# A change to a kernel

A Trainium2 kernel in raw Bass. Each change is traced through the code before it is run; then its result is given, and at the end why.

## The inputs

From the reference program:

~~~python
D_MODEL = 1024
BATCH = 1
SEQ = 512
DEPTH = 2
GRID_W = 64
CTX_LEN = 256
HEAD_DIM = 64
ATT_HEADS = (D_MODEL // 2) // HEAD_DIM
ATT_KV_HEADS = ATT_HEADS // 4
ATT_GROUP = ATT_HEADS // ATT_KV_HEADS
ATT_WIDTH = ATT_HEADS * HEAD_DIM
KV_WIDTH = ATT_KV_HEADS * HEAD_DIM
WINDOW = 128
BLOCK = 128
ROPE_BASE = 10000.0
RWKV_HEADS = (D_MODEL // 2) // HEAD_DIM
RWKV_WIDTH = RWKV_HEADS * HEAD_DIM
DECAY_LORA = 64
ICLR_LORA = 64
GATE_LORA = 128
MLP_HIDDEN = 4 * D_MODEL
N_EVEN = (DEPTH + 1) // 2
N_ODD = DEPTH // 2
NORM_EPS = 1e-6
GN_EPS = 64e-5
ATT_SPLITS = (ATT_WIDTH, KV_WIDTH, KV_WIDTH)
RWKV_SPLITS = (RWKV_WIDTH, RWKV_WIDTH, RWKV_WIDTH, DECAY_LORA, DECAY_LORA, ICLR_LORA, ICLR_LORA, GATE_LORA)
ATT_IN_WIDTH = ATT_WIDTH + 2 * KV_WIDTH
RWKV_IN_WIDTH = 3 * RWKV_WIDTH + 2 * DECAY_LORA + 2 * ICLR_LORA + GATE_LORA
AB_IN_WIDTH = ATT_IN_WIDTH + RWKV_IN_WIDTH
MIX_WIDTH = ATT_WIDTH + RWKV_WIDTH
F32 = jnp.float32
_drawn_inputs = setup_inputs
def setup_inputs(seed: int = 0) -> dict:
    key = jax.random.key(seed)
    ks = jax.random.split(key, 26)
    D = D_MODEL
    def nrm(k, shape, s):
        return jax.random.normal(k, shape, F32) * s
    return {
        'x': nrm(ks[0], (BATCH, SEQ, D), 1.0),
        'c': nrm(ks[1], (BATCH, D), 1.0),
        'ctx': nrm(ks[2], (BATCH, CTX_LEN, D), 1.0),
        'c_ctx': nrm(ks[3], (D,), 1.0),
        'mod_w': nrm(ks[4], (DEPTH, D, 6 * D), 0.5 * D ** -0.5),
        'mod_b': nrm(ks[5], (DEPTH, 6 * D), 0.02),
        'norm_g': 1.0 + nrm(ks[6], (DEPTH, 4, D), 0.02),
        'mlp_w1': nrm(ks[7], (DEPTH, D, MLP_HIDDEN), D ** -0.5),
        'mlp_w2': nrm(ks[8], (DEPTH, MLP_HIDDEN, D), MLP_HIDDEN ** -0.5),
        'ab_w_in': nrm(ks[9], (N_EVEN, D, AB_IN_WIDTH), D ** -0.5),
        'ab_w_out': nrm(ks[10], (N_EVEN, MIX_WIDTH, D), MIX_WIDTH ** -0.5),
        'att_sink': nrm(ks[11], (N_EVEN, ATT_HEADS), 0.5),
        'rwkv_mu': jax.random.uniform(ks[12], (N_EVEN, RWKV_IN_WIDTH), F32, 0.0, 1.0),
        'rwkv_w0': nrm(ks[13], (N_EVEN, 2, RWKV_WIDTH), 0.5),
        'rwkv_w2': nrm(ks[14], (N_EVEN, 2, DECAY_LORA, RWKV_WIDTH), 0.5 * DECAY_LORA ** -0.5),
        'rwkv_a0': nrm(ks[15], (N_EVEN, 2, RWKV_WIDTH), 0.5),
        'rwkv_a2': nrm(ks[16], (N_EVEN, 2, ICLR_LORA, RWKV_WIDTH), 0.5 * ICLR_LORA ** -0.5),
        'rwkv_g2': nrm(ks[17], (N_EVEN, GATE_LORA, RWKV_WIDTH), GATE_LORA ** -0.5),
        'rwkv_kk': 0.85 + nrm(ks[18], (N_EVEN, RWKV_WIDTH), 0.05),
        'rwkv_ka': 1.0 + nrm(ks[19], (N_EVEN, RWKV_WIDTH), 0.05),
        'rwkv_rk': nrm(ks[20], (N_EVEN, RWKV_HEADS, HEAD_DIM), 0.1),
        'rwkv_ln_w': 1.0 + nrm(ks[21], (N_EVEN, RWKV_WIDTH), 0.02),
        'rwkv_ln_b': nrm(ks[22], (N_EVEN, RWKV_WIDTH), 0.02),
        'conv_w_in': nrm(ks[23], (N_ODD, D, 3 * D), D ** -0.5),
        'conv_w': nrm(ks[24], (N_ODD, 3, D), 3.0 ** -0.5),
        'conv_w_out': nrm(ks[25], (N_ODD, D, D), D ** -0.5),
    }
def setup_inputs(seed=0):
    import zlib
    import numpy as np
    out = dict(_drawn_inputs(seed))
    spreads = {}
    factors = {'norm_g': 2.715,
     'att_sink': 64.0,
     'rwkv_w2': 2.894,
     'rwkv_kk': 61.21,
     'rwkv_ka': 2.758,
     'rwkv_ln_w': 38.814,
     'rwkv_ln_b': 34.924}
    for name, (base, spread) in spreads.items():
        noise = np.random.default_rng([zlib.crc32(name.encode()), seed]).standard_normal(out[name].shape)
        drawn = base * np.exp(spread * noise) if base else spread * noise
        out[name] = __import__('jax').numpy.asarray(drawn.astype(out[name].dtype))
    for name, factor in factors.items():
        out[name] = (out[name] * factor).astype(out[name].dtype)
    return out
~~~

## The kernel

This version passes the check below. Parts that the changes do not touch are left out, as marked.

~~~python
_PRM = [("modb0", 48), ("modb1", 48), ("g00", 8), ("g01", 8), ("g02", 8), ("g03", 8), ("g10", 8), ("g11", 8),
        ("g12", 8), ("g13", 8), ("mu", 15), ("w0", 8), ("a0", 8), ("kk", 4), ("ka", 4), ("rk", 4), ("lnw", 4),
        ("lnb", 4), ("cw", 24), ("sink", 8), ("c", 16)]
_CST = [("ident", 128), ("ones", 128), ("onesh", 128), ("scan", 768), ("nupper", 64), ("upper_eq", 64), ("nlvl1", 64),
        ("eye64", 64), ("lvl", 5 * 64), ("fold", 2)]
_CSA = [("rot", 128), ("cos", 512), ("sin", 512), ("band_lo", 128), ("band_hi", 128)]
def _columns(table):
    at, out = 0, {}
    for name, n in table:
        out[name] = (at, n)
        at += n
    return out, at
# ... lines 13 to 34 left out
def build(nc, A):
# ... lines 36 to 40 left out
    MUL, ADD, SUB, MAX, MIN = ALU.mult, ALU.add, ALU.subtract, ALU.max, ALU.min
    P = 128
    T = A["x"].shape[2]
    C = A["ctx"].shape[2]
    KT = A["x"].shape[1]
    N = C + T
    D = KT * P
    EPS, GN_EPS = 1e-6, 64e-5
    DECAY = 0.6065306597126334
    HD = 64
    PAIRS = 4
    Q = 64
    G = 2 * N // P
    GD = N // P
    GC = C // P
    NBLK = A["w"].shape[0]
    S_IN, S_MOD, S_OUT, S_MLP0, S_CIN, S_COUT, S_MLP1 = 0, 11, 35, 39, 71, 83, 87
# ... lines 58 to 61 left out
    csa_at, NCSA = _columns(_CSA)
# ... lines 63 to 67 left out
    def sb(stack, name, shape, dt=F32):
        return stack.enter_context(nc.sbuf_tensor(own(name), shape, dt))
    until_rwkv, until_mlp = ExitStack(), ExitStack()
    signals = {until_rwkv: [], until_mlp: [], top: []}
    def sems(stack, *names):
        out = [stack.enter_context(nc.semaphore(own(n))) for n in names]
        signals[stack] += out
        return out
# ... lines 76 to 78 left out
    class Chain:
        def __init__(self, eng, sem):
            self.eng, self.sem, self.n = eng, sem, 0
        def __call__(self, ins):
            self.n += 1
            ins.then_inc(self.sem, 1)
            self.eng.wait_ge(self.sem, self.n)
# ... lines 86 to 89 left out
    raw = [sb(top, f"raw{s}", [P, KT, 256]) for s in range(2)]
# ... lines 91 to 96 left out
    def bank(i, lo=0, hi=512):
        return psum[i // 2][:, (i % 2) * 512 + lo:(i % 2) * 512 + hi]
    def K(name, lo=0, hi=None):
        a, n = cst_at[name]
        return cst[:, a + lo:a + (n if hi is None else hi)]
# ... lines 102 to 104 left out
    def R(name, lo=0, hi=None):
        a, n = prm_at[name]
        return prm[:, a + lo:a + (n if hi is None else hi)]
    raw_loaded = sems(top, "raw_loaded0", "raw_loaded1")
    hi_ready = sems(top, "hi_ready0", "hi_ready1")
    split_ready = sems(top, "split_ready0", "split_ready1")
    mod_used = sems(top, "mod_used0", "mod_used1")
    tile_done = [sems(top, f"tile_done{s}0", f"tile_done{s}1") for s in range(2)]
    tile_free = [sems(top, f"tile_free{s}0", f"tile_free{s}1") for s in range(2)]
    def is_mod(n):
        return S_MOD <= n < S_OUT
    def nth(n):
        return sum(is_mod(m) == is_mod(n) for m in range(n % 2, n + 1, 2))
    def keep_warm(n, out, width=512):
        for _ in range(n):
            nc.tensor.matmul(out[:, 0:width], K("ones"), cst[:, 0:width], start=True, stop=True)
    TG = T // P
# ... lines 122 to 130 left out
    def sp_load(sp, n, up=0):
        sp.dma_start(raw[n % 2][:].rearrange("p k m -> p (k m)"), A["w"][n + up]).then_inc(raw_loaded[n % 2], 16)
    def sp_next(sp, n, up=0):
# ... lines 134 to 169 left out
    qT, rT = yb[:, 0:PAIRS, :], yb[:, PAIRS:KT, :]
    attT = qT
    kk2 = sb(mix, "kk2", [P, 2, PAIRS, N])
    kT, kkT = kk2[:, 0], kk2[:, 1]
    mixed_in = sb(mix, "mixed_in", [P, (PAIRS + 2) * N + T])
    vT = mixed_in[:, 0:PAIRS * N].rearrange("p (a n) -> p a n", n=N)
    lora = mixed_in[:, PAIRS * N:(PAIRS + 2) * N].rearrange("p (a n) -> p a n", n=N)
    gT = mixed_in[:, (PAIRS + 2) * N:]
    lw = sb(mix, "lw", [P, PAIRS, 2, P])
    att_in = ExitStack()
    att_buf = sb(att_in, "att_buf", [P, NCSA + 2 * N])
# ... lines 181 to 198 left out
        S = sems(until_rwkv, "const_in", "x_in", "cst_in", "csig", "cs_ready", "eps_ready", "early_used", "rows_ready", "folded",
                 "mod_ready", "sq_ready", "sq_used", "acc_ready", "ssum_done", "total_ready", "root_ready", "inv_ready",
                 "rst_done", "hf_ready", "hs_ready", "hhi_ready", "h_even", "h_odd", "dve_chain")
# ... lines 202 to 210 left out
            def _(sp):
                sp.dma_start(prm[:], A["prm"]).then_inc(const_in, 16)
                for n in range(EARLY - 1):
                    sp.dma_start(early[n], A["wm0"][n]).then_inc(early_in[n], 16)
                sp.wait_ge(early_used, 1)
                sp_load(sp, S_IN)
                sp.wait_ge(early_used, 2)
                sp.dma_start(early[EARLY - 1], A["wm0"][EARLY - 1]).then_inc(early_in[EARLY - 1], 16)
                sp.wait_ge(early_used, EARLY)
                sp_load(sp, S_IN + 1)
                sp_next(sp, S_IN)
# ... lines 222 to 349 left out
            def _(pool):
                pool_lo(pool, S_IN, W)
                for k in range(1, KT, 2):
                    pool.wait_ge(hhi_ready, k + 1)
                    nc.gpsimd.tensor_tensor(hT[1][:, k], hf[k % 4], hT[0][:, k].bitcast(F32), SUB)\
                        .then_inc(h_odd, 1)
                pool_lo(pool, S_IN + 1, W)
    xs = x[:].rearrange("p k t -> p (k t)")
# ... lines 358 to 363 stand in the diff
        nb = sb(st, "nb", [P, N + 2])
# ... lines 365 to 372 stand in the diff
            + [(vT[:, i, :], 0) for i in range(4)] + [(lora[:, i, :], 0) for i in range(2)] + [(gT[:], C)]
        mixed_tiles = [4, 5, 6, 7] + list(range(10, 21))
        NB = S_MOD - S_IN
# ... lines 376 to 379 left out
        with nc.Block() as block:
            @block.sync
            def _(sp):
# ... lines 383 to 389 stand in the diff
                sp.wait_ge(roped, PAIRS + 1)
                sp.wait_ge(tile_free[0][0], nth(S_IN + 4))
                for lo, hi in ((0, HD), (HD, P)):
                    sp.dma_start(key_swap[lo:hi], key_rot[P - hi:P - lo]).then_inc(swap_in, 16)
                sp.wait_ge(swap_in, 32)
                sp.wait_ge(later_in, 16 * PAIRS)
            @block.tensor
            def _(pe):
                def in_turn(n, tiles, spans):
                    s = n % 2
                    pe.wait_ge(split_ready[s], nth(n))
                    for m in range(tiles):
                        pe.wait_ge(tile_free[(n - 1) % 2][m], nth(n - 1))
                        for k in range(KT):
                            for w, e in ((0, 0), (0, 1), (1, 0)):
                                for lo, hi in spans:
# ... lines 406 to 412 stand in the diff
                    for g in range(GD):
# ... lines 414 to 417 left out
                    last.then_inc(kspread, 1)
                for n in range(S_IN + 1, S_MOD):
# ... lines 420 to 442 left out
                    if n == SUM_AT:
                        for p in range(PAIRS):
                            pe.wait_ge(ksq_ready, p + 1)
                            for g in range(GD):
                                at = 2 * (p * GD + g)
# ... lines 448 to 456 left out
            def _(pool):
                with pool.Fori(0, (NB - 3) // 2) as turn:
                    up = 2 * turn
                    for j in range(2):
                        pool_lo(pool, S_IN + 2 + j, W, up)
# ... lines 462 to 467 stand in the diff
                        nc.scalar.activation(kinv[:].rearrange("p g h -> p (g h)"), ksum, ACT.Sqrt).then_inc(kroot_ready, 1)
                    for m in range(2):
                        t = 2 * (n - S_IN) + m
# ... lines 471 to 476 stand in the diff
                        if t not in mixed_tiles:
# ... lines 478 to 480 left out
                        else:
# ... lines 482 to 490 left out
                            for lo, hi in segs:
                                i = nc.scalar.activation(d[:, lo - first:hi - first], acc(n, m, lo, hi), ACT.Copy,
                                                         scale=mus[:, 0, j:j + 1])
# ... lines 494 to 505 left out
            def _(dve):
# ... lines 507 to 518 left out
                for j in range(15):
# ... lines 520 to 535 left out
                    if m or j == 14:
# ... lines 537 to 543 left out
                        if n == SUM_AT:
# ... lines 545 to 547 left out
                            nc.vector.reciprocal(flat, flat).then_inc(kinv_ready, 1)
                        if n in INV_AT:
                            for p in range(2 * INV_AT.index(n), 2 * INV_AT.index(n) + 2):
                                dve.wait_ge(kspread, p + 1)
                                nc.vector.scalar_tensor_tensor(kkT[:, p, :], kT[:, p, :], R("kk", p, p + 1),
# ... lines 553 to 562 stand in the diff
        s_done, banded, max_ready, exp_ready, pt_done, pt_ready, o_done, o_ready, ot_done, dve_chain = S
        units = [(i, b, h) for i in range(PAIRS) for b in range(NQ) for h in range(2)]
        NU = len(units)
        def keys(b):
            return [j for j in (b - 1, b, b + 1) if 0 <= j < NQ]
        def width(u):
            return (2 + len(keys(units[u][1]))) * P
        def transposed_at(u, c):
            return bank(4 + u % 2, c * P, (c + 1) * P) if c < 4 else bank(6 + u % 2, 0, P)
# ... lines 572 to 579 stand in the diff
                    act.wait_ge(max_ready, u + 1)
                    if u >= 2:
# ... lines 582 to 584 left out
                    nc.scalar.activation(pr[u % 2][:, 0:width(u)], psum[u % 2][:, 0:width(u)], ACT.Exp,
                                         bias=nmx[:, e:e + 1], scale=HD ** -0.5,
                                         accum_out=rs[:, e:e + 1]).then_inc(exp_ready, 1)
                    nc.scalar.activation(es[:, e:e + 1], R("sink", 2 * i + h, 2 * i + h + 1), ACT.Exp,
                                         bias=nmx[:, e:e + 1], scale=1.0).then_inc(exp_ready, 1)
# ... lines 590 to 599 left out
                for u in range(NU + 1):
                    if u < NU:
# ... lines 602 to 608 stand in the diff
                def scores(u):
                    i, b, h = units[u]
# ... lines 611 to 616 left out
                    at = C + js[0] * P
# ... lines 618 to 663 left out
            def _(dve):
                link = Chain(dve, dve_chain)
                bands = [0]
                def maximum(u):
# ... lines 668 to 676 left out
                            bands[0] += 1
                    dve.wait_ge(banded, bands[0])
# ... lines 679 to 684 stand in the diff
                    link(nc.vector.tensor_tensor(den[:, e:e + 1], rs[:, e:e + 1], es[:, e:e + 1], ADD))
                    link(nc.vector.reciprocal(den[:, e:e + 1], den[:, e:e + 1]))
                def output(u):
                    i, b, h = units[u]
                    e = u % 4
                    dve.wait_ge(o_done, u + 1)
                    nc.vector.tensor_scalar(oS[:, i, b, h * HD:(h + 1) * HD], out_at(u), den[:, e:e + 1], None,
# ... lines 692 to 757 stand in the diff
        kind = ORDER[i][0] in BY_ACT
        before = sum((k in BY_ACT) == kind for k, _ in ORDER[:i + 1])
        return (b_act, NACT * p + before) if kind else (b_dve, NDVE * p + before)
    def ring(i, b, lo=0, hi=384):
# ... lines 762 to 769 stand in the diff
    with nc.Block() as block:
        @block.sync
        def _(sp):
            for n in range(S_MOD, S_OUT):
# ... lines 774 to 780 stand in the diff
                r = raw[n % 2]
                b = n - S_MOD
                pool.wait_ge(raw_loaded[n % 2], 16 * (n // 2 + 1))
                nc.gpsimd.tensor_tensor(r[:], r[:], cs[:, :, 0].unsqueeze(2).to_broadcast([P, KT, 256]), MUL)\
                    .then_inc(mprod_ready, 1)
# ... lines 786 to 790 left out
            def key_products(p):
# ... lines 792 to 796 left out
                i.then_inc(kpk_ready, 1)
                for d in range(2):
                    for k, lo, hi in in_order(d, kkT[:, p, :]):
                        i = nc.gpsimd.tensor_tensor(BT[:, d, lo:hi], BT[:, d, lo:hi], k, MUL)
# ... lines 801 to 807 stand in the diff
                for t in range(TURNS):
                    modulation(S_MOD + TURNS * p + t, t)
        @block.tensor
        def _(pe):
            def lora_piece(p, i):
# ... lines 813 to 821 stand in the diff
                    last = nc.tensor.transpose(ring(i, g // 3, (g % 3) * P, (g % 3 + 1) * P),
                                               src[:, g * P:(g + 1) * P], K("ident"))
                return last
            def products(i, d, kind):
                for g in range(GC if kind in ("RB", "RK") else 0, GD):
                    for c in range(2):
                        for h in range(2):
# ... lines 829 to 833 left out
                            at = (g - (GC if kind in ("RB", "RK") else 0)) * Q
# ... lines 835 to 980 left out
            def results(p):
# ... lines 982 to 1027 left out
                for d in (1, 0):
# ... lines 1029 to 1032 left out
                    for g in range(GD):
                        for c in range(2):
                            for h in range(2):
                                o = bank((6 if d == 0 else 0) + c, g * Q, (g + 1) * Q)[half(h)]
                                r = slice(h * Q, (h + 1) * Q)
                                nc.tensor.matmul(o, btt[half(c), d, g, r], EF[half(c), d, g, h, 1, :], start=True,
                                                 stop=False)
# ... lines 1040 to 1047 stand in the diff
                results(p)
            pe.wait_ge(g_ready, 2 * PAIRS)
            for s in range(1, STEPS + 1):
                for d in range(2):
                    if s > 1:
                        pe.wait_ge(z_ready, 2 * STEPS * (PAIRS - 1) + 2 * (s - 2) + d + 1)
# ... lines 1054 to 1058 left out
                    last.then_inc(c_done, 1)
# ... lines 1060 to 1062 left out
        def _(act):
            def gate(p, i):
# ... lines 1065 to 1083 stand in the diff
            def reversed_values(p):
                act.wait_ge(prod_ready, 2 * p + 2)
                nc.scalar.activation(Pn[:, 0, 0:C], vT[:, p, 0:C][:, ::-1], ACT.Copy)
                nc.scalar.activation(Pn[:, 0, C:N], vT[:, p, C:N][:, ::-1], ACT.Copy).then_inc(vr_ready, 1)
# ... lines 1088 to 1128 left out
            def results(p):
                for k in range(3):
# ... lines 1131 to 1134 left out
                    i.then_inc(ef_ready, 1)
                act.wait_ge(y0_done, p + 1)
                own = psum[2][:, :].rearrange("p (c d g j) -> p d c g j", c=2, d=2, j=Q)
# ... lines 1138 to 1156 stand in the diff
            def cumulate(p, d):
                dve.wait_ge(sig_ready, NP * p + 4)
                nc.vector.tensor_tensor_scan(AT_[:, d, :], K("scan"), AT_[:, d, :], 0.0, MUL, ADD).then_inc(cum_ready, 1)
            def key_sums(p):
                dve.wait_ge(kpk_ready, p + 1)
# ... lines 1162 to 1174 stand in the diff
                for k, lo, hi in in_order(1, kkT[:, p, :]):
                    o = AT_[:, 1, lo:hi].rearrange("p (g c j) -> p g c j", c=2, j=Q)[:, :, ::-1, :]
                    i = nc.vector.tensor_tensor(o, k.rearrange("p (g c j) -> p g c j", c=2, j=Q),
                                                Pp[:, 1, lo // Q:hi // Q, 0:Q].rearrange("p (g c) j -> p g c j", c=2), MUL)
                i.then_inc(at_ready, 1)
            def receptance(p):
                r = rT[:, p, :]
                for d in range(2):
                    i = nc.vector.tensor_tensor(RT[:, d, :].rearrange("p (n j) -> p n j", j=Q),
                                                (r[:, ::-1] if d else r).rearrange("p (n j) -> p n j", j=Q),
                                                Pp[:, d, C // Q:NCH, 1:Q + 1], MUL)
                i.then_inc(rt_ready, 1)
# ... lines 1187 to 1254 left out
            def features(p):
                key_sums(p)
                scaled_keys(p)
                decayed(p)
            def results(p):
# ... lines 1260 to 1282 left out
                nc.vector.tensor_tensor(o, own[:, 1], o, ADD).then_inc(y0_ready, 1)
                for d in (1, 0):
                    dve.wait_ge(g_done, 2 * p + 2 - d)
                    pc = PC[:, p % 3, NCH * d:NCH * d + NCH].rearrange("p (g c) -> p c g", c=2)
# ... lines 1287 to 1298 stand in the diff
                results(p)
            for s in range(1, STEPS + 1):
                for d in range(2):
                    dve.wait_ge(c_done, STEPS * (PAIRS - 1) + 2 * (s - 1) + d + 1)
                    nc.vector.scalar_tensor_tensor(Z[:, d, s - 1, :], bank(6 + d, (s % 2) * Q, (s % 2 + 1) * Q),
                                                   PC[:, (PAIRS - 1) % 3, NCH * d + s:NCH * d + s + 1],
                                                   GP[:, d, s * Q:(s + 1) * Q], MUL, ADD).then_inc(z_ready, 1)
# ... lines 1306 to 1311 stand in the diff
    h = [sb(out_proj, f"ho{i}", [P, KT, T], F32R) for i in range(2)]
    with ExitStack() as st:
# ... lines 1314 to 1316 left out
        S = sems(top, "mean_done", "yc_ready", "gsq_ready", "gsum_done", "root_ready", "ginv_ready", "gate_done", "gated",
# ... lines 1318 to 1324 left out
            def _(sp):
                for j in range(2):
                    sp_next(sp, S_OUT + j)
                sp.wait_ge(x_back, 16)
# ... lines 1329 to 1408 left out
            def _(pool):
                pool_lo(pool, S_OUT, W)
                pool.wait_ge(hi_made, 1)
                nc.gpsimd.tensor_tensor(h[1][:, 0:PAIRS, :], attT, h[0][:, 0:PAIRS, :].bitcast(F32), SUB)\
                    .then_inc(lo_made, 1)
                for i in range(PAIRS):
                    pool.wait_ge(hi_made, i + 2)
                    nc.gpsimd.tensor_tensor(h[1][:, PAIRS + i, :], rT[:, i, :], h[0][:, PAIRS + i, :].bitcast(F32),
                                            SUB).then_inc(lo_made, 1)
# ... lines 1418 to 1438 left out
                def _(dve):
                    beside(dve)
            if squares:
                @block.vector
                def _(dve):
                    for t in range(KT):
                        n = n0 + t // 2
                        dve.wait_ge(tile_free[n % 2][t % 2], nth(n))
                        squares.add(dve, t)
            ahead = following is not None
            @block.sync
            def _(sp):
                with sp.Fori(0, nb // 2 - 1 + ahead) as turn:
                    up = 2 * turn
                    for j in range(2):
                        sp_next(sp, n0 + 2 + j, up)
            @block.gpsimd
            def _(pool):
                with pool.Fori(0, nb // 2 - 1 + ahead) as turn:
                    up = 2 * turn
                    for j in range(2):
                        pool_lo(pool, n0 + 2 + j, W, up)
            @block.tensor
            def _(pe):
                pe_block(pe, n0 + 1, W, h, parts=one)
                with pe.Fori(0, nb // 2 - 1) as turn:
                    up = 2 * turn
                    for j in range(2):
                        pe_block(pe, n0 + 2 + j, W, h, up=up, parts=one)
                if squares:
                    squares.over_channels(pe)
                if ahead:
                    following(pe)
# ... lines 1472 to 1503 left out
                    def _(sp):
                        for j in range(2):
                            sp_next(sp, n0 + j)
# ... lines 1507 to 1538 left out
                    def _(pe):
                        pe.wait_ge(inv_ready, 1)
                        over_partitions(pe, rcol[:, 0, :], bank(6)).then_inc(rst_done, 1)
# ... lines 1542 to 1618 left out
                def _(pool):
                    if rounds == 2:
                        pool_lo(pool, n0, W)
                    if rounds == 2:
                        pool_lo(pool, n0 + 1, W)
                        for k in range(1, KT, 2):
                            pool.wait_ge(hhi_ready, k + 1)
                            nc.gpsimd.tensor_tensor(h[1][:, k], hf[k % 4][:], h[0][:, k].bitcast(F32), SUB)\
                                .then_inc(h_odd, 1)
    def mlp(n0, last_phase, late=None):
        with ExitStack() as st:
            if late is not None:
                mraw = sb(st, "mraw", [P, KT, 256])
                mprod = sb(st, "mprod", [P, KT, 256])
                L = sems(top, "mraw_loaded", "mprod_free", "mprod_ready", "mprod_half", "mprod_quarter")
# ... lines 1634 to 1641 left out
            with nc.Block() as block:
# ... lines 1643 to 1725 left out
                def _(dve):
# ... lines 1727 to 1755 left out
                        quarter(up + 8, False)
                    quarter(NB - 8, False, True)
# ... lines 1758 to 1764 stand in the diff
    h = [sb(tail, f"hm{i}", [P, KT, T], F32R) for i in range(2)]
    late_stack = ExitStack()
# ... lines 1767 to 1772 left out
    with ExitStack() as st:
        gates = sb(st, "gates", [P, 2 * KT, T])
        u = sb(st, "u", [P, KT, T + 2])
        S = sems(top, "c_ready", "chi_ready", "clo_ready", "conv_chain")
# ... lines 1777 to 1818 left out
def kernel(**inputs):
# ... lines 1820 to 1824 left out
    T, C, D = v["x"].shape[1], v["ctx"].shape[1], v["x"].shape[2]
# ... lines 1826 to 1856 left out
    at, n = _columns(_PRM)
    prm = np.concatenate([parts[name].reshape(128, -1) for name, _ in _PRM], axis=1)
    assert prm.shape == (128, n)
    lw = np.stack([v["rwkv_w2"][0], v["rwkv_a2"][0]], 0).reshape(2, 128, 4, 128).transpose(2, 1, 0, 3)
# ... lines 1861 to 1868 left out
    A = {k: nc.dram_tensor(k + "_in", a.shape, mybir.dt.from_np(a.dtype), kind="ExternalInput").ap()
         for k, a in arrays.items()}
# ... lines 1871 to 1875 left out
~~~

## The check

Each version is built for the chip and then run in the instruction-level simulator with its race detector on. The run must end, and the outputs must be finite and agree with the reference within bounds. A version can fail by a data race, a semaphore race, a deadlock, NaN or inf, wrong values, a read of memory that it has not written, or a refusal by the build. The simulator fills memory that was never written with NaN and refuses most reads of bytes that still belong to an earlier tile.

## Change 1, to the kernel above

~~~diff
--- before.py
+++ after.py
@@ -358,6 +358,32 @@
     key_rot, key_swap, rope0, rope1 = xs[:, 0:N], xs[:, N:2 * N], xs[:, 3 * N:3 * N + T], xs[:, 3 * N + T:3 * N + 2 * T]
     vtok = xs[:, 2 * N:3 * N].rearrange("p (g c) -> p g c", c=P)
     neg_sink = small[:, 32:40]
+    NCH = N // Q
+    GL = GD - GC
+    TURNS = (S_OUT - S_MOD) // PAIRS
+    LVL = 5
+    STEPS = NCH - 2
+    PIECES = [(kind, seg, d) for kind in range(2) for seg in range(2) for d in range(2)]
+    SEG = ((0, C), (C, N))
+    NP = len(PIECES)
+    LORA_BANK = (1, 2, 3, 4, 5, 6, 7, 1)
+    sigma = [raw[kind][:].rearrange("p k m -> p (k m)")[:, 0:2 * N].rearrange("p (d n) -> p d n", d=2) for kind in range(2)]
+    g2 = lw[:].rearrange("p a k m -> p (a k m)")[:, 0:PAIRS * P]
+    names = ("lora_done", "sig_ready", "cum_ready", "decay_ready", "kp_ready", "kpk_ready", "bb_ready", "prod_ready",
+             "at_ready", "rt_ready", "vr_ready", "bs_ready", "bonus_done", "bonus_ready", "mod_done", "mod_added",
+             "mprod_ready", "b_item", "b_act", "b_dve", "b_done", "x_ready", "s1_done", "w_ready", "t_done", "xt_ready",
+             "s2_done", "xf_ready", "ef_done", "ef_ready", "rp_done", "rp_ready", "am_done", "am_ready",
+             "y0_done", "y0a_ready", "y0_ready", "g_done", "g_ready", "c_done", "z_ready", "y_done", "y_ready",
+             "rw_chain", "ones_ready", "ksum_ready")
+    g2_in, = sems(until_mlp, "g2_in")
+    S = sems(until_mlp, *names, "x_back")
+    (lora_done, sig_ready, cum_ready, decay_ready, kp_ready, kpk_ready, bb_ready, prod_ready, at_ready, rt_ready,
+     vr_ready, bs_ready, bonus_done, bonus_ready, mod_done, mod_added, mprod_ready, b_item, b_act, b_dve, b_done,
+     x_ready, s1_done, w_ready, t_done, xt_ready, s2_done, xf_ready, ef_done, ef_ready, rp_done, rp_ready,
+     am_done, am_ready, y0_done, y0a_ready, y0_ready, g_done, g_ready, c_done, z_ready, y_done, y_ready, rw_chain,
+     ones_ready, ksum_ready, x_back) = S
+    def in_order(d, ap):
+        return ((ap[:, 0:N], 0, N),) if d == 0 else ((ap[:, 0:C][:, ::-1], 0, C), (ap[:, C:N][:, ::-1], C, N))
     Q_AT, K_AT, SUM_AT, INV_AT = S_IN + 2, S_IN + 5, S_IN + 7, (S_IN + 8, S_IN + 9)
     with ExitStack() as st:
         pad = [sb(st, f"pad{i}", [P, N + 4]) for i in range(2)]
@@ -365,8 +391,8 @@
         kinv = sb(st, "kinv", [P, PAIRS * GD, 2])
         mus = small[:, 2:32].rearrange("p (a j) -> p a j", a=2)
         S = sems(until_rwkv, "csa_in", "later_in", "swap_in", "mus_ready", "pad_ready", "pad_used", "mixed", "rot_done", "roped",
-                 "vt_done", "ksq_ready", "ksum_done", "kroot_ready", "kinv_ready", "kspread", "knormed", "dve_chain")
-        (csa_in, later_in, swap_in, mus_ready, pad_ready, pad_used, mixed, rot_done, roped, vt_done, ksq_ready, ksum_done,
+                 "vt_done", "tanh_ready", "ksq_ready", "ksum_done", "kroot_ready", "kinv_ready", "kspread", "knormed", "dve_chain")
+        (csa_in, later_in, swap_in, mus_ready, pad_ready, pad_used, mixed, rot_done, roped, vt_done, tanh_ready, ksq_ready, ksum_done,
          kroot_ready, kinv_ready, kspread, knormed, dve_chain) = S
         dest = [(qT[:, i, :], C) for i in range(4)] + [(rT[:, i, :], C) for i in range(4)] \
             + [(kvT[:, i, :], 0) for i in range(2)] + [(kT[:, i, :], 0) for i in range(4)] \
@@ -383,7 +409,7 @@
                 sp.dma_start(csa[:], A["csa"]).then_inc(csa_in, 16)
                 for i in range(PAIRS):
                     sp.dma_start(lw[:, i], A["lw"][i]).then_inc(later_in, 16)
-                with sp.Fori(0, (NB - 1) // 2) as turn:
+                with sp.Fori(0, (NB - 3) // 2) as turn:
                     up = 2 * turn
                     for j in range(2):
                         sp_next(sp, S_IN + 1 + j, up)
@@ -406,7 +432,24 @@
                                     last = nc.tensor.matmul(acc(n, m, lo, hi), W[w][s][:, k, m * P:(m + 1) * P],
                                                             hT[e][:, k, lo:hi], start=k == w == e == 0,
                                                             stop=(k == KT - 1 and w == 1))
+                            if n == S_MOD - 1 and k == 2:
+                                lora_pieces()
                         last.then_inc(tile_done[s][m], 1)
+                def lora_pieces():
+                    pe.wait_ge(later_in, 16 * PAIRS)
+                    pe.wait_ge(tile_free[(S_MOD - 2) % 2][1], nth(S_MOD - 2))
+                    pe.wait_ge(tanh_ready, 1)
+                    for i, (kind, seg, d) in enumerate(PIECES):
+                        if i == 3:
+                            pe.wait_ge(knormed, PAIRS)
+                        if i == 4:
+                            pe.wait_ge(mixed, 14)
+                        if i == NP - 1:
+                            pe.wait_ge(sig_ready, 1)
+                        lo, hi = SEG[seg]
+                        r = slice(d * HD, (d + 1) * HD)
+                        nc.tensor.matmul(bank(LORA_BANK[i], 0, hi - lo), lw[r, 0, kind, :], lora[r, kind, lo:hi],
+                                         start=True, stop=True).then_inc(lora_done, 1)
                 def spread(p):
                     if p >= 2:
                         pe.wait_ge(knormed, p - 1)
@@ -462,6 +505,17 @@
                 pool_lo(pool, S_MOD - 1, W)
             @block.scalar
             def _(act):
+                def gates():
+                    act.wait_ge(mixed, 13)
+                    nc.scalar.activation(lora[:, 0, :], lora[:, 0, :], ACT.Tanh).then_inc(tanh_ready, 1)
+                    for s in range(2):
+                        act.wait_ge(split_ready[(S_MOD - 1 - s) % 2], nth(S_MOD - 1 - s))
+                    for i, (kind, seg, d) in enumerate(PIECES):
+                        lo, hi = SEG[seg]
+                        act.wait_ge(lora_done, i + 1)
+                        o = sigma[kind][:, d, lo:hi]
+                        nc.scalar.activation(o[:, ::-1] if d else o, bank(LORA_BANK[i], 0, hi - lo), ACT.Sigmoid,
+                                             bias=R("a0" if kind else "w0", 4 * d, 4 * d + 1)).then_inc(sig_ready, 1)
                 for n in range(S_IN, S_MOD):
                     if n == SUM_AT + 1:
                         act.wait_ge(ksum_done, 1)
@@ -471,6 +525,8 @@
                         if t > 20:
                             act.sem_inc(tile_free[n % 2][1], 1)
                             continue
+                        if t == 20:
+                            gates()
                         act.wait_ge(tile_done[n % 2][m], nth(n))
                         d, first = dest[t]
                         segs = ((0, C), (C, N))[first > 0:]
@@ -553,10 +609,28 @@
                                                                psum[2 + p % 2][:, 0:N], MUL, MUL).then_inc(knormed, 1)
     proj.close()
     NQ = T // P
+    rw_sb = ExitStack()
+    AT_, BT, KTL = (sb(rw_sb, n, [P, 2, N]) for n in ("at", "bt", "kt"))
+    RT = sb(rw_sb, "rt", [P, 2, T])
+    Pp = sb(rw_sb, "Pp", [P, 2, NCH, Q + 1])
+    Pn = sb(rw_sb, "Pn", [P, 2, N])
+    bs = sb(rw_sb, "bs", [P, T])
+    oka = sb(rw_sb, "oka", [P, PAIRS])
+    PC = sb(rw_sb, "PC", [P, 3, 2 * NCH])
+    AM = sb(rw_sb, "AM", [P, 2, GD, 2, 2, Q])
+    btt, ktt, vtt = (sb(rw_sb, n, [P, 2, GD, P]) for n in ("b_tok", "k_tok", "v_tok"))
+    XM = sb(rw_sb, "XM", [P, 2, 2, GD, 2, Q])
+    XT, MT = XM[:, 0], XM[:, 1]
+    RKT = sb(rw_sb, "RKT", [P, 2, GL, 2, Q])
+    Rp = att_buf[:, 0:2 * T].rearrange("p (d t) -> p d t", d=2)
+    Z = sb(rw_sb, "Z", [P, 2, STEPS, Q])
+    msum = att_buf[:, NCSA:NCSA + TURNS * 256].rearrange("p (t m) -> p t m", m=256)
     with ExitStack() as st:
-        pr = [sb(st, f"prob{i}", [P, 5 * P]) for i in range(2)]
-        pt = [sb(st, f"probT{i}", [P, 5 * P]) for i in range(2)]
-        oS = sb(st, "oS", [P, PAIRS, NQ, P])
+        shared = AM[:].rearrange("p d g h w j -> p (d g h w j)")
+        pr = [shared[:, i * 5 * P:(i + 1) * 5 * P] for i in range(2)]
+        pt = [shared[:, (2 + i) * 5 * P:(3 + i) * 5 * P] for i in range(2)]
+        oS = XM[:].rearrange("p a d g h j -> p (a d g h j)")[:, 0:PAIRS * NQ * P].rearrange("p (a b c) -> p a b c",
+                                                                                          b=NQ, c=P)
         mx, nmx, rs, es, den = (sb(st, n, [P, 4]) for n in ("mx", "nmx", "rs", "es", "den"))
         S = sems(until_rwkv, "s_done", "banded", "max_ready", "exp_ready", "pt_done", "pt_ready", "o_done", "o_ready", "ot_done",
                  "dve_chain")
@@ -572,8 +646,68 @@
         def out_at(u):
             return bank(6 + u % 2, P, P + HD)
         with nc.Block() as block:
+            @block.sync
+            def _(sp):
+                sp.wait_ge(kp_ready, 1)
+                sp.wait_ge(bb_ready, 1)
+                sp_load(sp, S_MOD)
+                sp.wait_ge(cum_ready, 2)
+                sp_load(sp, S_MOD + 1)
+            @block.gpsimd
+            def _(pool):
+                nc.gpsimd.memset(Pp[:].rearrange("p d n j -> p (d n) j")[:, :, 0:1], 1.0)
+                pool.wait_ge(kp_ready, 1)
+                for d in range(2):
+                    for k, lo, hi in in_order(d, kT[:, 0, :]):
+                        i = nc.gpsimd.tensor_tensor(KTL[:, d, lo:hi], KTL[:, d, lo:hi], k, MUL)
+                i.then_inc(kpk_ready, 1)
+                for d in range(2):
+                    for k, lo, hi in in_order(d, kkT[:, 0, :]):
+                        i = nc.gpsimd.tensor_tensor(BT[:, d, lo:hi], sigma[1][:, d, lo:hi], k, MUL)
+                i.then_inc(bb_ready, 1)
+                pool.wait_ge(kpk_ready, 1)
+                nc.gpsimd.tensor_tensor(bs[:], KTL[:, 0, C:N], KTL[:, 1, C:N][:, ::-1], ADD).then_inc(ksum_ready, 1)
+                pool.wait_ge(decay_ready, 4)
+                pool.wait_ge(ksum_ready, 1)
+                nc.gpsimd.tensor_tensor(KTL[:], KTL[:], Pn[:], MUL).then_inc(prod_ready, 1)
+                pool.wait_ge(bb_ready, 1)
+                nc.gpsimd.tensor_tensor(BT[:], BT[:], Pn[:], MUL).then_inc(prod_ready, 1)
+                nc.gpsimd.tensor_copy(PC[:, 0, :], Pp[:].rearrange("p d n j -> p (d n) j")[:, :, Q])
+                nc.gpsimd.tensor_tensor(AT_[:, 0, :].rearrange("p (n j) -> p n j", j=Q),
+                                        kkT[:, 0, :].rearrange("p (n j) -> p n j", j=Q), Pp[:, 0, :, 0:Q], MUL)
+                for k, lo, hi in in_order(1, kkT[:, 0, :]):
+                    i = nc.gpsimd.tensor_tensor(AT_[:, 1, lo:hi].rearrange("p (g c j) -> p g c j", c=2, j=Q)[:, :, ::-1, :],
+                                                k.rearrange("p (g c j) -> p g c j", c=2, j=Q),
+                                                Pp[:, 1, lo // Q:hi // Q, 0:Q].rearrange("p (g c) j -> p g c j", c=2), MUL)
+                i.then_inc(at_ready, 1)
+                for d in range(2):
+                    i = nc.gpsimd.tensor_tensor(RT[:, d, :].rearrange("p (n j) -> p n j", j=Q),
+                                                (rT[:, 0, ::-1] if d else rT[:, 0, :]).rearrange("p (n j) -> p n j", j=Q),
+                                                Pp[:, d, C // Q:NCH, 1:Q + 1], MUL)
+                i.then_inc(rt_ready, 1)
             @block.scalar
             def _(act):
+                def first_pair(u):
+                    if u in (2, 3):
+                        d = u - 2
+                        act.wait_ge(ones_ready, 1)
+                        i = nc.scalar.activation(KTL[:, d], sigma[1][:, d], ACT.Identity, scale=R("ka", 0, 1),
+                                                 bias=oka[:, 0:1])
+                        if d:
+                            i.then_inc(kp_ready, 1)
+                    if u in (8, 12):
+                        d = (u - 8) // 4
+                        act.wait_ge(cum_ready, d + 1)
+                        nc.scalar.activation(Pp[:, d, :, 1:Q + 1], AT_[:, d, :].rearrange("p (n j) -> p n j", j=Q),
+                                             ACT.Exp, scale=-DECAY).then_inc(decay_ready, 1)
+                    if u in (9, 13):
+                        d = (u - 9) // 4
+                        nc.scalar.activation(Pn[:, d, :], AT_[:, d, :], ACT.Exp, scale=DECAY).then_inc(decay_ready, 1)
+                    if u == 27:
+                        act.wait_ge(prod_ready, 2)
+                        nc.scalar.activation(Pn[:, 0, 0:C], vT[:, 0, 0:C][:, ::-1], ACT.Copy)
+                    if u == 28:
+                        nc.scalar.activation(Pn[:, 0, C:N], vT[:, 0, C:N][:, ::-1], ACT.Copy).then_inc(vr_ready, 1)
                 def exponentials(u):
                     i, b, h = units[u]
                     e = u % 4
@@ -602,7 +736,7 @@
                         exponentials(u)
                     if u >= 1:
                         transposed(u - 1)
-                nc.scalar.activation(lora[:, 0, :], lora[:, 0, :], ACT.Tanh)
+                    first_pair(u)
                 nc.scalar.activation(gT[:], gT[:], ACT.Sigmoid)
             @block.tensor
             def _(pe):
@@ -679,6 +813,13 @@
                     link(nc.vector.reduce_max(mx[:, e:e + 1], t[:, 0:width(u)], AX.X))
                     nc.vector.tensor_scalar(nmx[:, e:e + 1], mx[:, e:e + 1], -(HD ** -0.5),
                                             neg_sink[:, 2 * i + h:2 * i + h + 1], MUL, MIN).then_inc(max_ready, 1)
+                def decay_sums(i):
+                    d, n = i // 4, N // 4
+                    lo = (i % 4) * n
+                    j = nc.vector.tensor_tensor_scan(AT_[:, d, lo:lo + n], K("scan", lo, lo + n),
+                                                     sigma[0][:, d, lo:lo + n], 0.0, MUL, ADD)
+                    if i % 4 == 3:
+                        j.then_inc(cum_ready, 1)
                 def denominator(u):
                     e = u % 4
                     dve.wait_ge(exp_ready, 2 * u + 2)
@@ -692,66 +833,31 @@
                                             MUL).then_inc(o_ready, 1)
                 maximum(0)
                 maximum(1)
+                nc.vector.tensor_scalar(oka[:], R("ka"), -1.0, 1.0, MUL, ADD).then_inc(ones_ready, 1)
                 for u in range(NU):
                     denominator(u)
                     if u + 2 < NU:
                         maximum(u + 2)
                     if u >= 1:
                         output(u - 1)
+                    if 2 <= u < 10:
+                        decay_sums(u - 2)
                 output(NU - 1)
                 for i in range(PAIRS):
                     dve.wait_ge(ot_done, i + 1)
                     nc.vector.tensor_copy(attT[:, i, :], bank(i))
-    att_in.close()
-    NCH = N // Q
-    GL = GD - GC
-    TURNS = (S_OUT - S_MOD) // PAIRS
-    LVL = 5
-    STEPS = NCH - 2
-    drw, rw_sb = ExitStack(), ExitStack()
-    g2 = sb(drw, "g2", [P, PAIRS * P])
-    AT_, BT, KTL = (sb(rw_sb, n, [P, 2, N]) for n in ("at", "bt", "kt"))
-    RT = sb(rw_sb, "rt", [P, 2, T])
-    Pp = sb(rw_sb, "Pp", [P, 2, NCH, Q + 1])
-    Pn = sb(rw_sb, "Pn", [P, 2, N])
-    bs = sb(rw_sb, "bs", [P, T])
-    oka = sb(rw_sb, "oka", [P, PAIRS])
-    PC = sb(rw_sb, "PC", [P, 3, 2 * NCH])
-    AM = sb(rw_sb, "AM", [P, 2, GD, 2, 2, Q])
-    btt, ktt, vtt = (sb(rw_sb, n, [P, 2, GD, P]) for n in ("b_tok", "k_tok", "v_tok"))
-    XT, MT = (sb(rw_sb, n, [P, 2, GD, 2, Q]) for n in ("XT", "MT"))
-    RKT = sb(rw_sb, "RKT", [P, 2, GL, 2, Q])
-    Rp = sb(rw_sb, "Rp", [P, 2, T])
-    Z = sb(rw_sb, "Z", [P, 2, STEPS, Q])
-    msum = sb(rw_sb, "msum", [P, TURNS, 256])
     LT = xs[:, 0:2 * N].rearrange("p (d g q j) -> p d g q j", d=2, g=GD, q=2)
     X = xs[:, 2 * N:4 * N].rearrange("p (d g q j) -> p d g q j", d=2, g=GD, q=2)
     EF = xs[:, 0:4 * N].rearrange("p (d g h w j) -> p d g h w j", d=2, g=GD, h=2, w=2)
     RBT = xs[:, 4 * N:4 * N + 2 * T].rearrange("p (d g h j) -> p d g h j", d=2, g=GL, h=2)
     W1 = MT
     Am, GP = kk2[:, :, 0, :], kk2[:, :, 1, :]
-    names = ("lora_done", "sig_ready", "cum_ready", "exp_ready", "kp_ready", "kpk_ready", "bb_ready", "prod_ready",
-             "at_ready", "rt_ready", "vr_ready", "bs_ready", "bonus_done", "bonus_ready", "mod_done", "mod_added",
-             "mprod_ready", "b_item", "b_act", "b_dve", "b_done", "x_ready", "s1_done", "w_ready", "t_done", "xt_ready",
-             "s2_done", "xf_ready", "ef_done", "ef_ready", "rp_done", "rp_ready", "am_done", "am_ready",
-             "y0_done", "y0a_ready", "y0_ready", "g_done", "g_ready", "c_done", "z_ready", "y_done", "y_ready",
-             "dve_chain", "ones_ready", "pc_ready")
-    g2_in, = sems(until_mlp, "g2_in")
-    S = sems(until_mlp, *names, "x_back")
-    (lora_done, sig_ready, cum_ready, exp_ready, kp_ready, kpk_ready, bb_ready, prod_ready, at_ready, rt_ready,
-     vr_ready, bs_ready, bonus_done, bonus_ready, mod_done, mod_added, mprod_ready, b_item, b_act, b_dve, b_done,
-     x_ready, s1_done, w_ready, t_done, xt_ready, s2_done, xf_ready, ef_done, ef_ready, rp_done, rp_ready,
-     am_done, am_ready, y0_done, y0a_ready, y0_ready, g_done, g_ready, c_done, z_ready, y_done, y_ready, dve_chain,
-     ones_ready, pc_ready, x_back) = S
     PAIR_OF = (2, 1, 0, 3)
     ORDER = (("v", 0), ("M", 0), ("v", 1), ("M", 1), ("L", 0), ("a", 0), ("LT", 0), ("a", 1), ("L", 1), ("b", 0),
              ("LT", 1), ("MV", 0), ("RB", 0), ("MV", 1), ("RK", 0), ("b", 1), ("RB", 1), ("k", 0), ("RK", 1), ("k", 1))
     BY_ACT = ("a", "b", "k", "v", "MV")
     NACT = sum(kind in BY_ACT for kind, _ in ORDER)
     NDVE = len(ORDER) - NACT
-    PIECES = [(kind, seg, d) for kind in range(2) for seg in range(2) for d in range(2)]
-    SEG = ((0, C), (C, N))
-    NP = len(PIECES)
     def half(i):
         return slice(i * Q, (i + 1) * Q)
     def evacuated(p, i):
@@ -762,8 +868,6 @@
         return bank(2 * PAIR_OF[i % 4] + b, lo, hi)
     def both_banks(k, n=384):
         return psum[k][:, :].rearrange("p (b w) -> p b w", b=2)[:, :, 0:n]
-    def in_order(d, ap):
-        return ((ap[:, 0:N], 0, N),) if d == 0 else ((ap[:, 0:C][:, ::-1], 0, C), (ap[:, C:N][:, ::-1], C, N))
     def natural_chunks(ap, d):
         m = ap.rearrange("p (m j) -> p m j", j=Q)
         return (m if d == 0 else m[:, ::-1, :]).rearrange("p (g c) j -> p c g j", c=2)
@@ -774,7 +878,7 @@
                 sp_next(sp, n)
             sp.wait_ge(g_done, 2 * PAIRS)
             sp.dma_start(x[:], A["x"]).then_inc(x_back, 16)
-            sp.dma_start(g2[:], A["g2"]).then_inc(g2_in, 16)
+            sp.dma_start(g2, A["g2"]).then_inc(g2_in, 16)
         @block.gpsimd
         def _(pool):
             def modulation(n, t):
@@ -801,7 +905,8 @@
                 i.then_inc(bb_ready, 1)
             reset(pool, until_rwkv)
             for p in range(PAIRS):
-                key_products(p)
+                if p:
+                    key_products(p)
                 pool.wait_ge(at_ready, p + 1)
                 if p:
                     pool.wait_ge(mod_done, p)
@@ -813,9 +918,9 @@
                 kind, seg, d = PIECES[i]
                 lo, hi = SEG[seg]
                 r = slice(d * HD, (d + 1) * HD)
-                if p and i:
+                if i:
                     pe.wait_ge(sig_ready, NP * p + i)
-                nc.tensor.matmul(bank(7 if p else i, 0, hi - lo), lw[r, p, kind, :], lora[r, kind, lo:hi], start=True, stop=True)\
+                nc.tensor.matmul(bank(7, 0, hi - lo), lw[r, p, kind, :], lora[r, kind, lo:hi], start=True, stop=True)\
                     .then_inc(lora_done, 1)
             def token_major(i, src):
                 for g in range(GD):
@@ -1040,8 +1145,6 @@
                                 last = nc.tensor.matmul(o, ktt[half(c), d, g, r], vtt[half(c), d, g, r], start=False,
                                                         stop=True)
                     last.then_inc(g_done, 1)
-            for i in range(NP):
-                lora_piece(0, i)
             for p in range(PAIRS):
                 chunk_matrices(p)
                 inverse(p)
@@ -1065,19 +1168,17 @@
                 kind, seg, d = PIECES[i]
                 lo, hi = SEG[seg]
                 act.wait_ge(lora_done, NP * p + i + 1)
-                if p and i == 0:
+                if i == 0:
                     act.wait_ge(b_done, p)
                 o = (BT if kind else AT_)[:, d, lo:hi]
-                nc.scalar.activation(o[:, ::-1] if d else o, bank(7 if p else i, 0, hi - lo), ACT.Sigmoid,
+                nc.scalar.activation(o[:, ::-1] if d else o, bank(7, 0, hi - lo), ACT.Sigmoid,
                                      bias=R("a0" if kind else "w0", 4 * d + p, 4 * d + p + 1)).then_inc(sig_ready, 1)
             def exponentials(p, d):
                 act.wait_ge(cum_ready, 2 * p + d + 1)
                 nc.scalar.activation(Pp[:, d, :, 1:Q + 1], AT_[:, d, :].rearrange("p (n j) -> p n j", j=Q), ACT.Exp,
-                                     scale=-DECAY).then_inc(exp_ready, 1)
-                nc.scalar.activation(Pn[:, d, :], AT_[:, d, :], ACT.Exp, scale=DECAY).then_inc(exp_ready, 1)
+                                     scale=-DECAY).then_inc(decay_ready, 1)
+                nc.scalar.activation(Pn[:, d, :], AT_[:, d, :], ACT.Exp, scale=DECAY).then_inc(decay_ready, 1)
             def keys(p):
-                if p == 0:
-                    act.wait_ge(ones_ready, 1)
                 act.wait_ge(sig_ready, NP * p + NP)
                 nc.scalar.activation(KTL[:], BT[:], ACT.Identity, scale=R("ka", p, p + 1), bias=oka[:, p:p + 1])\
                     .then_inc(kp_ready, 1)
@@ -1138,19 +1239,13 @@
                 nc.scalar.activation(natural_chunks(rT[:, p, :], 0), own[:, 0], ACT.Copy).then_inc(y0a_ready, 1)
                 if p < PAIRS - 1:
                     reversed_values(p + 1)
-            for i in range(NP):
-                gate(0, i)
-            keys(0)
-            exponentials(0, 0)
-            exponentials(0, 1)
-            reversed_values(0)
             for p in range(PAIRS):
                 chunk_matrices(p)
                 inverse(p)
                 results(p)
         @block.vector
         def _(dve):
-            link = Chain(dve, dve_chain)
+            link = Chain(dve, rw_chain)
             def wide(name, dims, lo=0, hi=None):
                 m = K(name, lo, hi).unsqueeze(1).unsqueeze(1)
                 return m.to_broadcast([P, *dims, Q])
@@ -1162,13 +1257,13 @@
                 link(nc.vector.tensor_tensor(bs[:], KTL[:, 0, C:N], KTL[:, 1, C:N][:, ::-1], ADD))
                 nc.vector.scalar_tensor_tensor(bs[:], bs[:], R("rk", p, p + 1), rT[:, p, :], MUL, MUL).then_inc(bs_ready, 1)
             def scaled_keys(p):
-                dve.wait_ge(exp_ready, 4 * p + 4)
+                dve.wait_ge(decay_ready, 4 * p + 4)
                 dve.wait_ge(bs_ready, p + 1)
                 nc.vector.tensor_tensor(KTL[:], KTL[:], Pn[:], MUL).then_inc(prod_ready, 1)
                 dve.wait_ge(bb_ready, p + 1)
                 nc.vector.tensor_tensor(BT[:], BT[:], Pn[:], MUL).then_inc(prod_ready, 1)
             def decayed(p):
-                dve.wait_ge(exp_ready, 4 * p + 4)
+                dve.wait_ge(decay_ready, 4 * p + 4)
                 nc.vector.tensor_copy(PC[:, p % 3, :], Pp[:].rearrange("p d n j -> p (d n) j")[:, :, Q])
                 nc.vector.tensor_tensor(AT_[:, 0, :].rearrange("p (n j) -> p n j", j=Q),
                                         kkT[:, p, :].rearrange("p (n j) -> p n j", j=Q), Pp[:, 0, :, 0:Q], MUL)
@@ -1287,12 +1382,7 @@
                     nc.vector.tensor_tensor(GP[:, d, :].rearrange("p (g c j) -> p c g j", c=2, j=Q),
                                             both_banks(3 if d == 0 else 0).rearrange("p b (g j) -> p b g j", j=Q),
                                             pc.unsqueeze(3).to_broadcast([P, 2, GD, Q]), MUL).then_inc(g_ready, 1)
-            nc.vector.memset(Pp[:].rearrange("p d n j -> p (d n) j")[:, :, 0:1], 1.0)
-            nc.vector.tensor_scalar(oka[:], R("ka"), -1.0, 1.0, MUL, ADD).then_inc(ones_ready, 1)
-            cumulate(0, 0)
-            cumulate(0, 1)
-            features(0)
-            receptance(0)
+            nc.vector.scalar_tensor_tensor(bs[:], bs[:], R("rk", 0, 1), rT[:, 0, :], MUL, MUL).then_inc(bs_ready, 1)
             for p in range(PAIRS):
                 chunk_matrices(p)
                 inverse(p)
@@ -1306,6 +1396,7 @@
             state_output(PAIRS - 1)
     until_rwkv.close()
     rw_sb.close()
+    att_in.close()
     one = ((lambda s, m: 2 * s + m, (0, T)),)
     out_proj = ExitStack()
     W = [[sb(out_proj, f"wo{i}{s}", [P, KT, 256], F32R) for s in range(2)] for i in range(2)]
@@ -1758,7 +1849,6 @@
     with ExitStack() as st:
         dense(S_OUT, 4, lambda t: yb[:, t, :], W, h, SquareSum(st))
     out_proj.close()
-    drw.close()
     mix.close()
     tail = ExitStack()
     W = [[sb(tail, f"v{i}{s}", [P, KT, 256], F32R) for s in range(2)] for i in range(2)]
~~~

### Trace

1. Hunks in order.
 - Constants, `g2` (now a view of `lw`), the until_mlp semaphores and `in_order` move up; `sigma` (a view of `raw`) is new. `decay_ready`, `rw_chain` and `ksum_ready` take the places of three names.
 - Projection: `tanh_ready` is added, the `sp_next` loop runs two loads fewer, PE gets `lora_pieces` (banks 1-7), ACT gets `gates`.
 - `rw_sb` is allocated before attention. `pr`/`pt` lie in `AM`, `oS` in `XM`, `Rp`/`msum` in `att_buf`.
 - Attention: new SP and Pool blocks, `first_pair` on ACT, `oka` and `decay_sums` on DVE.
 - RWKV block: the pair 0 preamble goes from PE, ACT, Pool and DVE. `att_in.close()` comes later, `drw` is gone.

2. Weight loads. Does some block lose a load? SP first loads 0 and 1, and `sp_next(S_IN)` brings 2, so `sp_next(n)` loads n+2. NB=11. The old loop ran n=1..10 and loaded 3..12. The new one runs 4 turns, n=1..8, loading 3..10. Blocks 11 and 12 come from the two `sp_load` lines in attention. Slot 1 then has six loads (1,3,5,7,9,11), and Pool's wait `16 * (n // 2 + 1)` at n=11 is 96. Counts match.

3. `sigma` over `raw`. Can ACT write while a split still reads? `gates` waits `split_ready` for blocks 10 and 9, and no load follows in that block. Later, slot 1 is overwritten by DMA after `kp_ready` 1 (the ACT readers at u=2,3) and `bb_ready` 1 (the Pool reader). Slot 0 is overwritten after `cum_ready` 2, the last DVE scan. Closed for both slots.

4. Does the ACT/PE exchange at n=10 hang? PE runs k=0..2 of tile 20, then waits `tile_free` of tile 19 and `tanh_ready`. ACT has issued the evacuation of tile 19 before t=20. `gates` needs `mixed` 13: mixed tiles 4-7 and 10-20 put tile 18 at j=12, so 13 means lora[0] is finished. `mixed` 14 covers lora[1], and i==4 is the first kind 1 piece. ACT needs no tile 20 result before the pieces, and its split work for block 10 must already be issued, since `gates` stands directly before the old `tile_done` wait. `knormed` 4 needs `kspread` 4. DVE asks for it at n=9, but PE's spread calls are in left-out lines. INV_AT = 8, 9 is consistent with PE issuing them before turn 10; nothing printed contradicts it. One tile runs at n=10: 2688/128 = 21 tiles, and ACT skips t>20.

5. PSUM banks of the pieces. PE's wait on `tile_free[(n - 1) % 2][m]` indicates that acc depends on m: psum[m]. Tile 20 is then in psum[0], banks 0 and 1. Pieces 0 and 7 use bank 1 with start=True. Would that clear tile 20's sums? Tile 20 is `gT` with first = C, so 512 columns, exactly one bank if acc puts (C,N) in bank 0. The Trainium skill's PSUM page limits the clearing to the written bank. The acc mapping is left out; `LORA_BANK` skips 0 and uses all the others, which fits that reading. Banks 2, 3 follow the release of tile 19. Banks 4-7 follow `knormed` 4. The second use of bank 1 waits `sig_ready` 1. The printed lines show no conflict.

6. Space in bytes. `rw_sb`: AT/BT/KTL 18432, RT 4096, Pp 6240, Pn 6144, bs 2048, oka 16, PC 288, AM 12288, three token buffers 18432, XM 12288, RKT 4096, Z 5120: 89488. With `att_buf` 2944*4 = 11776 that is 101264, plus 80 for the small attention statistics. The old RWKV phase held those 89488 plus Rp 4096, msum 6144, g2 2048 = 101776 without `att_buf`. The new peak of 101344 is lower. One semaphore is added net.

7. Overlays. pr+pt take 4*640 = 2560 of AM's 3072 elements; oS takes 4*4*128 = 2048 of XM's 3072. First-pair work writes neither. msum is 6*256 = 1536 = 2N, beginning at NCSA; Rp is 1024 of the 1408 csa columns. Both are used only after attention. `g2` is loaded after `g_done` 8, when lw's last pair has been consumed, and lw lives in `mix`.

8. Pool chain for pair 0. KTL is written by ACT (`kp_ready`). bs waits `kpk_ready`. The in-place scaling waits `decay_ready` 4 and `ksum_ready`, so bs has read the unscaled KTL. BT waits `bb_ready`. The write to AT_ follows ACT's last read of it through `decay_ready` 4. Column 0 of Pp comes from Pool's memset. The Trainium skill's GPSIMD page says each core keeps to its own 16 partitions in these operations and starts its share of the next after finishing its own, and the memset precedes instructions whose completion has been waited for. All operands are in SBUF. Values: the same reversal and products as `decayed` and `receptance`.

9. ACT and DVE in attention. u=2 waits `ones_ready`, issued after maximum(1). u=8 waits `cum_ready` 1: DVE gives it at u=5, needing exponentials only to 5 and scores to 7. u=12 waits `cum_ready` 2 from DVE's u=9. u=27 waits `prod_ready` 2, which needs `decay_ready` 4 from u=13, so no cycle forms; Pn is overwritten only after both products have read it. The quarter scans are 192 = 3 chunks of 64. Starting each at 0.0 equals the full scan if the mask is zero at each chunk start, which PC's per-chunk sums at column Q require. Does `exp_ready` clash? Attention has its own; the pair's is `decay_ready`.

10. RWKV start. Counts on entry: lora_done 8, sig_ready 8, cum 2, decay 4, kp 1, kpk 1, bb 1, prod 2, at 1, rt 1, vr 1. The first DVE instruction completes bs and gives bs_ready 1. Pool skips `key_products(0)`. Pieces for p>=1 wait `NP * p + i`, as before. These semaphores are in until_mlp, so `reset(pool, until_rwkv)` leaves them alone.

11. Weighing: the riskiest new access is the start=True write of pieces 0 and 7 to bank 1 inside tile 20's accumulation. The 512-column span of `gT` fits bank 0 alone, though the mapping line is unseen; for reuse, `pe.wait_ge(sig_ready, 1)` closes it. Sigma's reuse of raw is closed by the `split_ready`, `kp_ready`, `bb_ready` and `cum_ready` waits. No fault follows from the printed lines; the forecast is a pass.

Verdict before the run: it passes the check (chance of passing: 80 in 100).

### Result

The version passed the check. It also gave the right result on a Trainium2 chip.

## Why change 1 passed

A near version read memory that it had not written, or went out of bounds:

~~~text
RuntimeError: Attempt to read data for sbuf tensor Pn (id: 36) accessed memory that's potentially conflicting with
  - h1 (line 69, 
~~~

From that version to this one (the hunks that bear on the fault; 4 others are left out):

~~~diff
--- before.py
+++ after.py
@@ -370,16 +370,16 @@
     sigma = [raw[kind][:].rearrange("p k m -> p (k m)")[:, 0:2 * N].rearrange("p (d n) -> p d n", d=2) for kind in range(2)]
     g2 = lw[:].rearrange("p a k m -> p (a k m)")[:, 0:PAIRS * P]
-    names = ("lora_done", "sig_ready", "cum_ready", "exp_ready", "kp_ready", "kpk_ready", "bb_ready", "prod_ready",
+    names = ("lora_done", "sig_ready", "cum_ready", "decay_ready", "kp_ready", "kpk_ready", "bb_ready", "prod_ready",
              "at_ready", "rt_ready", "vr_ready", "bs_ready", "bonus_done", "bonus_ready", "mod_done", "mod_added",
              "mprod_ready", "b_item", "b_act", "b_dve", "b_done", "x_ready", "s1_done", "w_ready", "t_done", "xt_ready",
              "s2_done", "xf_ready", "ef_done", "ef_ready", "rp_done", "rp_ready", "am_done", "am_ready",
              "y0_done", "y0a_ready", "y0_ready", "g_done", "g_ready", "c_done", "z_ready", "y_done", "y_ready",
-             "dve_chain", "ones_ready", "ksum_ready")
+             "rw_chain", "ones_ready", "ksum_ready")
     g2_in, = sems(until_mlp, "g2_in")
     S = sems(until_mlp, *names, "x_back")
-    (lora_done, sig_ready, cum_ready, exp_ready, kp_ready, kpk_ready, bb_ready, prod_ready, at_ready, rt_ready,
+    (lora_done, sig_ready, cum_ready, decay_ready, kp_ready, kpk_ready, bb_ready, prod_ready, at_ready, rt_ready,
      vr_ready, bs_ready, bonus_done, bonus_ready, mod_done, mod_added, mprod_ready, b_item, b_act, b_dve, b_done,
      x_ready, s1_done, w_ready, t_done, xt_ready, s2_done, xf_ready, ef_done, ef_ready, rp_done, rp_ready,
-     am_done, am_ready, y0_done, y0a_ready, y0_ready, g_done, g_ready, c_done, z_ready, y_done, y_ready, dve_chain,
+     am_done, am_ready, y0_done, y0a_ready, y0_ready, g_done, g_ready, c_done, z_ready, y_done, y_ready, rw_chain,
      ones_ready, ksum_ready, x_back) = S
     def in_order(d, ap):
@@ -668,5 +668,5 @@
                 pool.wait_ge(kpk_ready, 1)
                 nc.gpsimd.tensor_tensor(bs[:], KTL[:, 0, C:N], KTL[:, 1, C:N][:, ::-1], ADD).then_inc(ksum_ready, 1)
-                pool.wait_ge(exp_ready, 4)
+                pool.wait_ge(decay_ready, 4)
                 pool.wait_ge(ksum_ready, 1)
                 nc.gpsimd.tensor_tensor(KTL[:], KTL[:], Pn[:], MUL).then_inc(prod_ready, 1)
@@ -700,8 +700,8 @@
                         act.wait_ge(cum_ready, d + 1)
                         nc.scalar.activation(Pp[:, d, :, 1:Q + 1], AT_[:, d, :].rearrange("p (n j) -> p n j", j=Q),
-                                             ACT.Exp, scale=-DECAY).then_inc(exp_ready, 1)
+                                             ACT.Exp, scale=-DECAY).then_inc(decay_ready, 1)
                     if u in (9, 13):
                         d = (u - 9) // 4
-                        nc.scalar.activation(Pn[:, d, :], AT_[:, d, :], ACT.Exp, scale=DECAY).then_inc(exp_ready, 1)
+                        nc.scalar.activation(Pn[:, d, :], AT_[:, d, :], ACT.Exp, scale=DECAY).then_inc(decay_ready, 1)
                     if u == 27:
                         act.wait_ge(prod_ready, 2)
~~~

The easiest place to break was the name that orders Pool's first read of `Pn`. The moved unpack of `names` now stands before the attention phase, and attention's own unpack rebinds `exp_ready` and `dve_chain`. By Python's rules the last binding made before the code runs is the one used.

In the near version `pool.wait_ge(exp_ready, 4)` therefore named attention's semaphore. Each unit gives it two increments, so it holds 4 after units 0 and 1. Pool also waits `kp_ready`, given at u=3, but `Pn` is first written at u=9 and u=13. Pool could then multiply `KTL` by a `Pn` that nobody had written. The message says this: a read of `Pn` meets bytes still in conflict with `h1`.

In this version the pair's four exponentials increment `decay_ready`, a name attention does not rebind, and `pool.wait_ge(decay_ready, 4)` passes only after both halves of `Pn` and `Pp` are written. Likewise `rw_chain` keeps the later `Chain` off attention's `dve_chain`. The deciding rule comes from the code; the message confirms the unwritten read.

The trace in hindsight. Step 9 decided it, with "Attention has its own; the pair's is `decay_ready`", and step 8 placed `Pn` behind `decay_ready` 4. Neither step says that attention's later unpack would rebind an equal name, and `rw_chain` against `dve_chain` was not examined. Step 11 named another access, the bank 1 write, as the riskiest. Steps 4 and 5 rested on left-out lines, the spread calls and the `acc` mapping, and step 9 inferred the scan mask; the pass settles these doubts for the simulator, and the separate chip run gave the right result.

To carry over. When semaphore unpacking is moved ahead of a phase that unpacks its own set in the same function, check every moved name against the later tuple, and resolve each wait and increment to the binding in force where it runs.
